# A change to a kernel

A Trainium2 kernel in raw Bass. Each change is traced through the code before it is run; then its result is given, and at the end why.

## The inputs

From the reference program:

~~~python
D_MODEL = 2048
BATCH = 1
SEQ = 256
DEPTH = 1
MIX_WIDTH = D_MODEL
POOL_WIDTH = MIX_WIDTH // 2
RWKV_WIDTH = MIX_WIDTH - POOL_WIDTH
POOL_WINDOWS = (2, 4, 8, 16)
N_POOL_GROUPS = len(POOL_WINDOWS)
POOL_GROUP = POOL_WIDTH // N_POOL_GROUPS
HEAD_SIZE = 64
N_RWKV_HEADS = RWKV_WIDTH // HEAD_SIZE
D_DECAY_LORA = 64
D_AAA_LORA = 64
D_MV_LORA = 32
D_GATE_LORA = 160
D_FF = 4 * D_MODEL
D_PLE = 256
NORM_EPS = 1e-6
GN_EPS = 64e-5
SHIFT_WIDTH = 3 * RWKV_WIDTH + D_DECAY_LORA + D_AAA_LORA + D_GATE_LORA
IN_WIDTH = POOL_WIDTH + SHIFT_WIDTH
GLA_HEADS = 4
GLA_DK = D_MODEL // 16
GLA_DV = D_MODEL // 8
GLA_GATE_RANK = 16
GLA_GATE_TAU = 16.0
GLA_CHUNK = 64
CONV_WIDTH = 4
NSA_HEADS = 8
NSA_KV_HEADS = 2
NSA_GROUP = NSA_HEADS // NSA_KV_HEADS
NSA_HEAD_DIM = 128
CMP_BLOCK = 32
CMP_STRIDE = 16
CMP_HIDDEN = 128
SEL_BLOCK = 64
SEL_TOPK = 16
WINDOW = 512
Q_BLOCK = 128
D_FF_2 = -(-8 * D_MODEL // (3 * 256)) * 256
EPS = 1e-6
NEG = -1e30
GLA_QK = GLA_HEADS * GLA_DK
def setup_inputs(seed=0):
    out = dict(first_inputs(seed))
    for name, value in second_inputs(seed + 1).items():
        if name != "x":
            out[name + "_2"] = value
    return out
def setup_inputs(seed=0):
    import zlib
    import numpy as np
    out = dict(_drawn_inputs(seed))
    spreads = {}
    factors = {'attn_norm': 3.089,
     'k_k': 6.054,
     'gn_g': 6.863,
     'gn_b': 6.575,
     'mlp_norm': 2.685,
     'ple_norm': 174.383,
     'attn_norm_g_2': 4.241,
     'gla_gate_w2_2': 3.24,
     'gla_gate_b_2': 64.0,
     'gla_norm_g_2': 6.719,
     'nsa_q_norm_g_2': 8.0,
     'nsa_kc_norm_g_2': 200.0,
     'nsa_ks_norm_g_2': 26.646,
     'nsa_kw_norm_g_2': 23.585,
     'cmp_k_pos_2': 8.0,
     'cmp_v_pos_2': 22.983,
     'ffn_norm_g_2': 12.669}
    for name, (base, spread) in spreads.items():
        noise = np.random.default_rng([zlib.crc32(name.encode()), seed]).standard_normal(out[name].shape)
        drawn = base * np.exp(spread * noise) if base else spread * noise
        out[name] = __import__('jax').numpy.asarray(drawn.astype(out[name].dtype))
    for name, factor in factors.items():
        out[name] = (out[name] * factor).astype(out[name].dtype)
    return out
~~~

## The kernel

This version passes the check below. Parts that the changes do not touch are left out, as marked.

~~~python
from contextlib import ExitStack
import numpy as np
import concourse.bass as bass
from concourse import mybir
F32 = mybir.dt.float32
ALU = mybir.AluOpType
ACT = mybir.ActivationFunctionType
AX = mybir.AxisListType.X
P = 128
T = 256
TT = T // P
D = 2048
KT = D // P
CW = 512
# ... lines 15 to 35 left out
    j = np.arange(C)[None, :]
    c = {}
    c["ident"] = np.eye(P)
    c["ones"] = np.ones((P, P))
    c["tri"] = np.concatenate([q < j, q <= j], 1)
    c["levels"] = np.concatenate([((q // b) % 2 == 1) & (j // b == q // b - 1) for b in LEVELS], 1)
    c["level1"] = (j % 2 == 1) & (q == j - 1)
    c["eye64"] = q == j
    c["headones"] = (p // C) == (np.arange(P)[None, :] // C)
    c["keep"] = np.broadcast_to(np.arange(T)[None, :] % C != 0, (P, T))
    t16 = np.arange(16)
    c["invcnt"] = np.broadcast_to(
        np.concatenate([1.0 / np.minimum(t16 + 1, w) for w in (2, 4, 8, 16)])[None, :], (P, 64))
    s = np.arange(P)[None, :]
    c["causal"] = np.concatenate([np.zeros((P, P)), np.where(s > p, NEG, 0.0)], 1)
    end = np.arange(NB)[None, :] * CST + CB - 1
    seen = np.concatenate([end <= p + P * t for t in range(TT)], 1)
    c["cmpseen"] = seen
    c["cmpbias"] = np.where(seen, 0.0, NEG)
    c["glamask"] = GDK ** -0.5 * np.concatenate(
        [((q // w) % 2 == 0) & (j // w == q // w + 1) for w in GLA_HALF] + [q == j], 1)
    return {k: np.asarray(v, np.float32) for k, v in c.items()}
CONST_AT = {}
def pack_constants():
    parts, at = constants(), 0
    for k, v in parts.items():
        CONST_AT[k] = (at, v.shape[1])
        at += v.shape[1]
    return np.ascontiguousarray(np.concatenate(list(parts.values()), 1))
ROWS = [[("attn_norm", 16), ("mlp_norm", 16), ("ple_norm", 16), ("attn_norm_g_2", 16), ("ffn_norm_g_2", 16),
         ("mu_shift", 26), ("mu_tail", 1), ("pool_scale", 8), ("w0", 8)],
        [("a0", 8), ("k_k", 8), ("k_a", 8), ("r_k", 8), ("gla_conv_w_2", 64), ("gla_gate_b_2", 4),
         ("gla_norm_g_2", 2), ("nsa_q_norm_g_2", 1), ("nsa_kc_norm_g_2", 1), ("nsa_ks_norm_g_2", 1),
         ("nsa_kw_norm_g_2", 1), ("gn_g", 8), ("gn_b", 8)]]
COL = {}
for _t, _rows in enumerate(ROWS):
    _at = P * _t
    for _n, _r in _rows:
        COL[_n] = _at
        _at += _r
    assert _at <= P * (_t + 1)
SIGNALS = """
    w_used const_loaded zeroed rows_loaded norm_turned waup_loaded gup_loaded y_ready x_loaded sum_step
    out_stored w_low x_low rms_placed side_turned z_copied x1_low in_low head_sums wa_ready kk_squared head_acts
    rkr_ready bk_ready bk_copied bk_turned ar_ready score_masked score_ready dt_ready d_turned d_ready d_added
    dt_added f_ready f_masked df_ready dft_ready shifted v_turned v_placed at_placed s_placed0 s_placed1
    zc_ready zc_copied u_ready u_placed0 u_placed1 s_ready pool_ready y_copied gate_copied yn_ready yn_turned
    ffn1_relu ffn1_low ptok_loaded side_copied pproj_loaded proj_ready groups_read half_used sw_loaded low_rank
    gw2_loaded silu_qk lb_in level_ready gsc_masked gsc_ready gv_turned gkv_copied gsc_summed gs_step o_copied
    go_ready gs_ready gqk_ready gk_turned gv_ready pos_loaded xc_ready on_ready on_turned nsq_ready k_sums
    hid_ready cmp_ready nk_ready on_read sc_read sc_ready kc_squared cs_read cs_ready att_out pt_copied
    prob_ready pt_ready pt_used gla_low ffn2_silu ffn2_mul ffn2_low act_step norm_mean norm_root
    w_high x0_loaded x1_loaded n1_dve n1_act x1_high in_high wag_shifted lc_ready sd_ready gn_var gn_root
    pool_out mixed_high mixed conv_done la_soft gd_ready gexp_ready level_diff level_exp gout_ready
    k_var k_root gla_high max_ready exp_done att_high dve_step x_high bonus_done ffn1_high fing_loaded
    wag_loaded0 wag_loaded1 glamask_loaded ffn2_high pool_step w_loaded0 w_loaded1 w_loaded2 w_loaded3
    chunk_summed chunk_scaled rs_ready rb_turned ffn2_scaled lr_ready
"""
def build(nc, inp, consts, out):
    ctx = ExitStack()
    places = {}
    def sbuf(name, shape, *r32_places):
        t = ctx.enter_context(nc.sbuf_tensor(name, shape, F32))
        at = nc.sbuf_base - 4 * int(np.prod(shape[1:]))
        places[name] = [(c, n, nc.alloc_sbuf_tensor_at(f"{name}_r{c}", [P, n], mybir.dt.float32r, offset=at + 4 * c))
                        for c, n in r32_places]
        return t
    def r32(ap, early=False):
        end = ap.offset + sum((n - 1) * step for step, n in list(ap.ap)[1:])
        known = places[ap.tensor.name]
        if ap.tensor.name == "arena":
            known = known[-EARLY:] if early else known[:-EARLY]
        for c, n, t in known:
            if c <= ap.offset and end < c + n:
                return bass.AP(tensor=t, offset=ap.offset - c, ap=[[n, P]] + [list(d) for d in ap.ap][1:])
    def high_of(ap, early=False):
        return r32(ap, early).bitcast(F32)
    xs = sbuf("xs", [P, TT, D])
    actT = sbuf("actT", [P, KT, T], (0, KT * T))
    ring = sbuf("ring", [P, 2, KT * CW], *((2048 * j, 2048) for j in range(8)))
    GLAMASK_AT = CONST_AT["glamask"][0]
    cst = sbuf("cst", [P, GLAMASK_AT])
# ... lines 118 to 126 stand in the diff
    R32_AT += [(SWL_AT, 56 * KT)]
    R32_AT += [(at // 8 * 8, n + 8) for at, n in ((Z_AT, 2048), (GA_AT, 2048))]
    EARLY = 2
    arena = sbuf("arena", [P, NA], *R32_AT)
    PS = ctx.enter_context(nc.psum_tensor("PS", [P, 8, 512], F32))
    S = {n: ctx.enter_context(nc.semaphore(n)) for n in SIGNALS.split()}
    def con(name):
        at, n = CONST_AT[name]
        return cst[:, at:at + n]
    def col(name, i=0):
        return pcol[:, COL[name] + i:COL[name] + i + 1]
    def split(v, dims):
        if len(dims) == 2:
            return v.rearrange("p (a b) -> p a b", a=dims[0])
        if len(dims) == 3:
            return v.rearrange("p (a b c) -> p a b c", a=dims[0], b=dims[1])
        if len(dims) == 4:
            return v.rearrange("p (a b c d) -> p a b c d", a=dims[0], b=dims[1], c=dims[2])
        return v
    def area(at, *dims):
        n = int(np.prod(dims))
        assert at + n <= NA, (at, dims)
        return split(arena[:, at:at + n], dims)
    def over(ap, n):
        return ap.unsqueeze(1).broadcast_to([ap.shape[0], n, ap.shape[1]])
    def along(ap, n):
        return ap.unsqueeze(len(ap.shape)).broadcast_to(list(ap.shape) + [n])
    ident, tri, eye64 = con("ident"), con("tri"), con("eye64")
    pair = [PS[:, 0:2, :], PS[:, 2:4, :]]
    def half(g):
        return pair[g].rearrange("p b (f t) -> p (b f) t", f=2)
    def out_rows(g):
        return pair[g].rearrange("p b (h t) -> p h b t", h=2)
    def by_half(a):
        return a.rearrange("p (h b) t -> p h b t", h=2)
    def unit_at(s, j):
        return ring[:, s, 2048 * j:2048 * (j + 1)]
    def half_at(s, q):
        return ring[:, s, 1024 * q:1024 * (q + 1)]
    def slot(s):
        return ring[:, s, :].rearrange("p (k n) -> p k n", k=KT)
    LO, HI = slice(0, C), slice(C, P)
    HALF = [LO, HI]
    ss, ms, sq, rs = (small[:, 2 * i:2 * i + 2] for i in range(4))
    gnm, gnv, gns = (small[:, 8 + 16 * i:24 + 16 * i] for i in range(3))
    ZW = T + 1
    Z = area(0, 27, ZW)
    zr, zk, zv = (Z[:, 8 * i:8 * i + 8, 1:ZW] for i in range(3))
    B = 27 * ZW
    tmp1, tmp2, lw, ga, kk = (area(B + 2048 * i, HM, T) for i in range(5))
    AR_AT = B + 5 * 2048
    AR = area(AR_AT, HM, NCH, P)
    BK = area(AR_AT + 4096, HM, NCH, P)
    SD_AT = AR_AT + 8192
    PEND = area(SD_AT + 512, HM, NCH)
    ZSB = area(SD_AT + 544, HM, C)
    prow = area(AR_AT + 5120, 2, P)
    wag = area(AR_AT, KT, 288)
    G = area(B, HM, 2, NCH, P)
    DTi = area(AR_AT + 4096, HM, NCH, C)
    Di = area(AR_AT + 6144, HM, NCH, C)
    Fi = area(B + 4 * 2048, HM, NCH, C)
    UVa = [area(AR_AT + 6144, 2, HM, 2, C), area(B + 4 * 2048, 2, HM, 2, C)]
    def UV(c):
        return UVa[c // 2][:, c % 2]
    xflat = xs[:, :, :].rearrange("p a b -> p (a b)")
    XH1, XL1 = ([unit_at(0, 2 * i + h).rearrange("p (k t) -> p k t", k=8) for h in range(2)] for i in range(2))
    HI_ZV, HI_GA, HI_A, HI_B = area(Z_AT, 2048), area(GA_AT, 2048), *(
        actT[:, 8 * h:8 * h + 8, :].rearrange("p k t -> p (k t)") for h in range(2))
    def high_at(u):
        if u < 2:
            return (HI_ZV, HI_GA)[u]
        return (HI_A, HI_B, HI_ZV)[(u - 2) % 3] if u < 16 else (HI_A, HI_B)[u % 2]
    def high_free(u):
        return 0 if u < 2 else 4 if u < 4 else u + 2 if 4 < u < 16 else 5 if u == 4 else u + 3
    omu = small[:, 8:32]
    VM = area(AR_AT + 4096, HM, T)
    INV = (2, 3, 0, 1)
    def pool_bank(q):
        return 6 + q % 2 if q < 5 else 3
    def BKtok(c):
        v = area(8 * ZW + c * 1024, 1024) if c < 2 else xflat[:, 0:RW]
        return v.rearrange("p (m j) -> p m j", m=HM)
    bonus = zr
    Ytok = area(16 * ZW, TT, RW)
    waup = xflat[:, 0:RW]
    PW = T + 16
    ZP = xflat[:, RW:RW + HM * PW].rearrange("p (m t) -> p m t", m=HM)
    PB = [xflat[:, RW + HM * PW + i * PW:RW + HM * PW + (i + 1) * PW] for i in range(2)]
    SD = [area(SD_AT, HM, C), ring[:, 1, 0:HM * C].rearrange("p (m i) -> p m i", m=HM)]
    DIF = VM
    GT = area(B + 2048, HM, T)
    XN1 = area(B, TT, D)
    gain1 = small[:, 64:80]
    RB1 = area(AR_AT + 5632, T)
    chunk_sums = small[:, 56:64].rearrange("p (t c) -> p t c", t=TT)
    gain4 = small[:, 64:80]
    scaled_sums = small[:, 80:88].rearrange("p (t c) -> p t c", t=TT)
    rs_fin, rs_n4, rs_sq, rs_gate, rs_n5, scaled_ss = (small[:, 88 + 2 * i:90 + 2 * i] for i in range(6))
    SQ_AT = 26000
    square_out = area(SQ_AT, CW)
    diagonal = area(SQ_AT, TT, P)
    RB = con("levels")[:, 0:T]
    frow = area(25088, P)[0:16]
    arow = frow
    gup, gup2 = ring[:, 1, 2048:3072], ring[0:32, 1, 3072:4096]
    poolw = ring[:, 1, 4096:6144].rearrange("p (q n) -> p q n", q=8)
    def high_home(n, i, j):
        at = 0
        if N_F1 <= n < N_GATE:
# ... lines 237 to 248 stand in the diff
    XH = area(XH_AT, KT, T)
    HTH, HTL = area(HTH_AT, KT, T), area(HTL_AT, KT, T)
    RQ = [area(8240 + 1024 * b, 4, T) for b in range(2)]
    pproj = area(8240, 4, 2, CW)
    ptok = area(AR_AT + 8192, TT, 256)
    pT = area(AR_AT + 8192, 2, T)
    fing = area(8240, 4, CW)
    TOK = {"n2": (HTH, HTL), "n3": (HTH, HTL), "n4": (XH, actT), "n5": (XH, HTL)}
    GC = 16 * (T + 3)
    ZG = area(0, 16, T + 3)
    LB = area(0, GH, T)
    WD = [area(1024 + 1024 * i, GH, T) for i in range(2)]
    Q1 = area(3072, GH, T)
    VTOK = area(0, TT, RW)
    KTOK = area(2048, TT, GH, GDK)
    GOQ = area(HTL_AT, 16, T)
    CV = area(GC + 4096, 16, T)
    OT = area(GC + 4096, TT, RW)
    XC = [area(10288 + 992 * i, CB, 31) for i in range(2)]
    actf = actT[:, :, :].rearrange("p k t -> p (k t)")
    gate_sb = split(actf[:, 3072:4096], (TT, CW))
    LRG, gates = area(16432, T), area(16688, TT, 24)
    LR = LRG[0:16]
    MX, SM, WT = (area(16736 + 48 * i, TT, 3, NH) for i in range(3))
    QSQ, KSQ = area(HTL_AT, 8, T), area(GC + 4096, 4, T)
    RK = area(GC + 5120, 2, 2 * T)
    NK = area(20992, 8, T)
    VSW = area(23040, 2, TT, 256)
    SWM = 56
    SWH, SW = area(24064, KT, SWM), area(SWL_AT, KT, SWM)
    SCT, SCTMP = area(24064, GH, TT, C), area(24576, 512)
    glamask = area(25088, len(GLA_HALF) + 1, C)
    GW2 = area(26000, 512)[0:16]
    K4 = area(25536, GH, T)
    GS = area(25536, GH, GDV)
    GDEC = small[:, 8:8 + GH * NCH].rearrange("p (h c) -> p h c", h=GH)
    CW2 = [area(24576 + 128 * i, P) for i in range(2)]
    PTAB = [area(24832 + 128 * i, P)[0:CB] for i in range(2)]
    HB = [area(25088 + 2 * i, 2) for i in range(2)]
    HID = [area(25092 + 30 * i, 2 * NB) for i in range(2)]
    KCMP = area(25152, 2 * NB)
    KCSQ = area(25182, 2 * NB)
    QKG = area(25212, 3)
    QRS, RSP = area(25215, TT, NH), area(25231, TT, NH)
    VCMP = area(24064, KVH, DH)[0:NB]
    PCM = area(24320, TT, NH, NB)
    PSW = [area(HIW_AT, 2, NH, P), area(XH_AT, 2, NH, T)]
    PTR = [area(8240 + 512 * i, 512) for i in range(4)]
    PTC = [area(10288 + 512 * i, 512)[0:NB] for i in range(4)]
    PT_BANKS = (2, 3, 6, 7)
    SOFTMAX = [(0, 0), (0, 1), (1, 0), (1, 1), (0, 2), (1, 2)]
    HIO = [area(at, 1024) for at in (18944, 19968, HTL_AT, HTL_AT + 1024)]
    first_sums = [PS[:, 4:6, :], PS[:, 6:8, :], PS[:, 4:6, :], PS[:, 4:6, :]]
    XH2 = HTH
    W = {n: a[0] if n not in ("final_norm", "x", "p") else a for n, a in inp.items()}
    W_final = inp["final_norm"]
    xin, xout = (a.rearrange("o (t p) d -> p (o t) d", p=P) for a in (inp["x"], out))
    def wcols(name, c0, n=CW, k0=0, nk=KT):
        return W[name].rearrange("(k p) n -> p k n", p=P)[:, k0:k0 + nk, c0:c0 + n]
    N_WAG, N_KRV, N_POOL, N_SMALL, N_OUT, N_F1, N_GATE = 0, 1, 7, 9, 10, 14, 46
    N_GLA, N_KCVC, N_KSVS, N_KWVW, N_GOQ, N_CMP, N_OUT2, N_REST2, N_F2, N_END = 50, 54, 55, 56, 57, 61, 62, 64, 66, 104
    F1_PARTS = 4
    F2_PARTS, F2_GROUPS = 3, 3
    F2_LAST = FF2 // CW - F2_PARTS * F2_GROUPS
    F2_N = 2 * F2_GROUPS + 4
    UNITS = {4: (0, 1, 2, 3), 3: (0, 1, 2), 2: (0, 2)}
    def used(n, i=None, per=2, unit=4):
        v = 4 * n + unit
        return v if i is None else i * (4 * per) + v
    def split_count(n, j, i=None, per=2):
        v = 4 * (n - N_OUT if n < N_KCVC else n - N_REST2 + N_KCVC - N_OUT) + j + 1
        if n > N_KCVC:
            v += 8 * (N_CMP - N_KCVC + N_REST2 - N_OUT2) + 1
        return v if i is None else i * (4 * per) + v
    def half_count(n, q):
        return 4 * (N_KCVC - N_OUT) + 8 * (n - N_KCVC - (n > N_CMP)) + (n > N_KCVC) + q + 1
    NARROW = half_count(N_KCVC, 7) + 1
    def counts(units, j):
        q = units.index(j)
        return (units[q + 1] if q + 1 < len(units) else 4) - j
# ... lines 329 to 336 left out
    def _(sp):
        def load(n, dsts, srcs, i=None, per=2):
            for h in range(2):
                if n >= 2:
                    whole = n - 2 in (N_POOL, N_POOL + 1, N_SMALL)
                    sp.wait_ge(S["w_used"], used(n - 2, i, per, 4 if whole else 2 * (h + 1)))
                sp.dma_start(dsts[h], srcs[h]).then_inc(S[f"w_loaded{2 * (n % 2) + h}"], 16)
        def k_halves(n, name, c0, nc=CW, k0=0, nk=KT // 2, i=None, per=2, step=0, k_step=0):
# ... lines 345 to 355 left out
        def column_halves(n, name, c0, i=None, per=2, step=0):
            w = W[name].rearrange("(k p) n -> p k n", p=P)
            dsts, srcs = [], []
            for h in range(2):
                at = c0 + h * CW // 2
                dsts.append(ring[:, n % 2, 4096 * h:4096 * (h + 1)].rearrange("p (k n) -> p k n", k=KT))
# ... lines 362 to 374 left out
        for t, rows in enumerate(ROWS):
            at = 0
            for name, n in rows:
# ... lines 378 to 380 left out
                elif name == "mu_tail":
                    dst, src = prow[at:at + 1, t, 0:32], W["mu_shift"][26 * P:].unsqueeze(0)
                elif name == "r_k":
                    src = W["r_k"].rearrange("(r e) c -> r (e c)", e=2)
                elif name == "gla_conv_w_2":
# ... lines 386 to 390 left out
        def unit_load(n, j):
            if n > N_KRV:
                sp.wait_ge(S["w_used"], used(n - 1, unit=j + 1))
# ... lines 394 to 399 left out
            sp.dma_start(unit_at(1, j).rearrange("p (k n) -> p k n", k=8 if n < N_POOL else KT), src)\
# ... lines 401 to 403 left out
        sp.wait_ge(S["norm_turned"], KT // 2)
# ... lines 405 to 410 left out
        sp.wait_ge(S["w_used"], used(N_POOL + 1, unit=2))
        sp.dma_start(gup, W["g_up"][0:P]).then_inc(S["gup_loaded"], 16)
        sp.dma_start(gup2, W["g_up"][P:]).then_inc(S["gup_loaded"], 16)
        sp.wait_ge(S["w_used"], used(N_POOL + 1, unit=3))
# ... lines 415 to 417 left out
        sp.wait_ge(S["w_used"], used(N_SMALL))
# ... lines 419 to 421 left out
        for i in range(F1_PARTS):
            for c in range(4):
                column_halves(N_F1 + c, "w_ffn_up", CW * c, i, 8, 4 * CW)
            for g in range(4):
                k_halves(N_F1 + 4 + g, "w_ffn_down", CW * g, i=i, per=8, k_step=KT)
        load_loop(N_GATE, 4, "w_ple_gate", 0)
        for i in range(2):
            for j in range(2):
                column_halves(N_GLA + j, "w_in_2", j * CW, i, step=2 * CW)
        for n in range(N_KCVC, N_GOQ):
            column_halves(n, "w_in_2", 4112 + CW * (n - N_KCVC))
# ... lines 433 to 440 left out
        def ffn2_part(n, c0, groups, i=None):
            for m in range(groups):
                for j, name in enumerate(("w_gate_2", "w_up_2")):
                    column_halves(n + 2 * m + j, name, c0 + m * CW, i, F2_N, F2_GROUPS * CW)
            for g in range(4):
                k_halves(n + 2 * groups + g, "w_down_2", CW * g, k0=c0 // P, nk=(8, 4) if groups == 3 else 4,
                         i=i, per=F2_N, k_step=4 * F2_GROUPS)
        for i in range(F2_PARTS):
            ffn2_part(N_F2, 0, F2_GROUPS, i)
        ffn2_part(N_F2 + F2_PARTS * F2_N, F2_PARTS * F2_GROUPS * CW, F2_LAST)
# ... lines 451 to 455 left out
    def _(pe):
# ... lines 457 to 460 left out
        def rows_out(n, dst, m, k_tiles=KT, f0=0):
# ... lines 462 to 473 left out
        def split_rows(n, g, tokens, i=None, per=2, fresh=None):
            xh, xl = tokens
            for j in range(4):
# ... lines 477 to 481 left out
                for f in range(2):
                    for k in range(8):
# ... lines 484 to 486 left out
                        mm = three(pair[g][:, f, h * T:(h + 1) * T], (wh[:, k, c], wl[:, k, c]),
                                   (xh[:, k0 + k, :], xl[:, k0 + k, :]), k0 + k == 0, k0 + k == KT - 1)
# ... lines 489 to 518 left out
        def first_tokens():
            pe.wait_ge(S["const_loaded"], 32)
            pe.transpose(PS[:, 7, 0:16], arow, ident[0:16, 0:16]).then_inc(S["side_turned"], 1)
            for j in range(KT // 2):
# ... lines 523 to 537 left out
        def narrow(f, n):
            for k in range(KT):
# ... lines 540 to 544 left out
                mm = pe.matmul(half(0)[0:n, f, :], wag[:, k, f * P:f * P + n], actT[:, k, :], start=(k == 0), stop=(k == KT - 1))
# ... lines 546 to 554 left out
        def split_kr(n):
            pe.wait_ge(S["z_copied"], n)
            for j in range(4):
# ... lines 558 to 563 left out
                for f in range(2):
                    for k in range(8):
                        c = slice(f * P, (f + 1) * P)
                        mm = three(pair[n % 2][:, f, h * T:(h + 1) * T], (wh[:, k, c], wl[:, k, c]),
                                   (XH1[j % 2][:, k, :], XL1[j % 2][:, k, :]), k0 + k == 0, k0 + k == KT - 1, True)
# ... lines 569 to 612 left out
        def pool_tile(q, half):
            u = 24 + q
            if half == 0:
# ... lines 616 to 618 left out
                elif q != 5:
                    pe.wait_ge(S["z_copied"], 7 + q if q < 5 else 8 + q)
            wh, wl = (a.rearrange("p (k n) -> p k n", k=KT) for a in (high_at(u), unit_at(1, q % 4)))
            for k in range(8 * half, 8 * half + 8):
                mm = three(PS[:, pool_bank(q), 0:T], (wh[:, k, :], wl[:, k, :]),
                           (XH1[half][:, k - 8 * half, :], XL1[half][:, k - 8 * half, :]), k == 0, k == KT - 1, True)
# ... lines 625 to 796 left out
        for c in range(4):
            pe.wait_ge(S["sum_step"], SUM["gate"] + c - 1)
            split_tokens(N_GATE + c, pair[c % 2], lambda k: gh[:, k, :], lambda k: gl[:, k, :],
# ... lines 800 to 802 left out
        for c in range(4):
# ... lines 804 to 806 left out
            split_rows(N_GLA + c, c % 2, TOK["n4"], fresh="n4" if c == 0 else None)
            if c == 0:
                factors_over_rows(1)
        def half_unit(n, q):
# ... lines 811 to 814 left out
            for f in range(2):
                c = slice(f * P, (f + 1) * P)
                for k in range(4):
                    dst, x = pair[g][:, f, h * T:(h + 1) * T], (XH[:, k0 + k, :], actT[:, k0 + k, :])
                    first, last = k0 + k == 0, k0 + k == KT - 1
# ... lines 820 to 824 left out
        for n in range(N_KCVC, N_GOQ):
            pe.wait_ge(S["groups_read"], 7 + n - N_KCVC)
            for q in range(8):
                half_unit(n, q)
            if n == N_KSVS:
                pe.wait_ge(S["w_low"], NARROW)
                for k in range(KT):
                    mm = three(PS[0:SWM, 4, 0:T], (SWH[:, k, :], SW[:, k, :]), (XH[:, k, :], actT[:, k, :]),
                               k == 0, k == KT - 1)
# ... lines 834 to 1053 left out
        for c in range(4):
# ... lines 1055 to 1057 left out
            for j in (2 * (c % 2), 2 * (c % 2) + 1):
                pe.wait_ge(S["w_low"], split_count(n, j))
                wh, wl = (a.rearrange("p (k n) -> p k n", k=4) for a in (high_home(n, i, j), unit_at(n % 2, j)))
                for k in range(4):
                    for t in range(TT):
                        x, tok = 8 + j % 2 * 4 + k, slice(t * P, (t + 1) * P)
                        mm = three(pair[c % 2][:, t, :], (XH2[:, x, tok], actT[:, x, tok]), (wh[:, k, :], wl[:, k, :]),
                                   x == 8, x == KT - 1)
# ... lines 1066 to 1068 left out
        def ffn2_part(n, groups, silus, sums, i=None, per=F2_N):
# ... lines 1070 to 1072 left out
            for m in range(groups):
                if m == 0:
                    pe.wait_ge(S["sum_step"], at(sums - 1, 4))
                else:
                    pe.wait_ge(S["ffn2_scaled"], at(silus + m, F2_GROUPS))
# ... lines 1078 to 1082 left out
                else:
                    pe.wait_ge(S["ffn2_mul"], at(silus + m, F2_GROUPS))
                split_rows(n + 2 * m + 1, 1, TOK["n5"], i, per)
            for g in range(4):
                if g < 2:
                    pe.wait_ge(S["ffn2_scaled" if g == 0 else "ffn2_mul"], at(silus + groups, F2_GROUPS))
                else:
                    pe.wait_ge(S["sum_step"], at(sums + g - 1, 4))
                split_tokens(n + 2 * groups + g, pair[g % 2], lambda k: HTH[:, k, :], lambda k: actT[:, k, :], i, per, units,
                             (lambda q: pe.wait_ge(S["ffn2_low"], at(silus + q + 1, F2_GROUPS))) if g == 0 else None)
        for i in range(F2_PARTS):
            ffn2_part(N_F2, F2_GROUPS, 0, SUM["ffn2"], i)
        ffn2_part(N_F2 + F2_PARTS * F2_N, F2_LAST, F2_PARTS * F2_GROUPS, SUM["ffn2"] + 4 * F2_PARTS)
    @block.scalar
    def _(act):
# ... lines 1098 to 1119 left out
        def tokens_high(p, gain, c):
            banks = 2 if p == "n4" else 4
            for j in (2 * c, 2 * c + 1):
                act.wait_ge(S["norm_turned"], KT // 2 * NORMS[p] + j + 1)
# ... lines 1124 to 1131 left out
        def high(n, js, i=None, per=2, units=UNITS[4], free=False):
            for j in js:
# ... lines 1134 to 1136 left out
                if not free:
                    act.wait_ge(S["w_used"], used(n - 1, i, per, min(j + 2, 4) if n == N_GLA else j + 1))
# ... lines 1139 to 1142 left out
        for j in range(1, KT // 2, 2):
# ... lines 1144 to 1171 left out
        def z_out(n):
            act.wait_ge(S["w_used"], used(n))
# ... lines 1174 to 1223 left out
        def pool_in(q):
            act.wait_ge(S["w_used"], used(N_POOL + q // 4, unit=q % 4 + 1))
# ... lines 1226 to 1255 left out
            copy(r32(XH[:, 4 * q:4 * q + 4, :]), actT[:, 4 * q:4 * q + 4, :]).then_inc(S["mixed_high"], 1)
        def pool_scaled(h):
            act.wait_ge(S["w_used"], used(N_SMALL, unit=1 + 3 * h))
            for m in range(4 * h, 4 * h + 4):
                copy(actT[:, m, :], PS[:, m // 2, m % 2 * T:(m % 2 + 1) * T], col("pool_scale", m)).then_inc(S["pool_out"], 1)
            act.wait_ge(S["pool_out"], 4 * h + 4)
            mixer_high(h)
        def gate_out(h):
            act.wait_ge(S["w_used"], used(N_SMALL, unit=2 + h))
            copy(GT[:, 4 * h:4 * h + 4, :].rearrange("p m t -> p (m t)"), banks4[:, 1024 * h:1024 * (h + 1)])\
                .then_inc(S["gate_copied"], 1)
        for c in range(NCH):
            act.wait_ge(S["u_ready"], c + 1)
            copy(UV(c)[LO, :, 0, :], PS[LO, 1, :].rearrange("p (m i) -> p m i", m=HM)).then_inc(S["u_placed0"], 1)
            if c < 3:
                pool_in(5 + c)
            if c < NCH - 1:
                act.wait_ge(S["sd_ready"], c + 1)
                copy(UV(c + 1)[LO, :, 0, :], SD[(c + 1) % 2][LO]).then_inc(S["s_placed0"], 1)
            if c == 0:
                high1(8, 3)
            if c < 2:
                place_v(c + 2)
            elif c == 2:
                group_root(0)
            if c % 2:
                t = c // 2
                act.wait_ge(S["y_ready"], c + 1)
                copy(Ytok[:, t, :].rearrange("p (m e i) -> p e m i", m=HM, e=2),
                     PS[:, 4 + 2 * t:6 + 2 * t, :].rearrange("p e (m i) -> p e m i", m=HM)).then_inc(S["y_copied"], 1)
        high(N_OUT, (0,), free=True)
        pool_scaled(0)
        group_root(1)
        high(N_OUT, (1,), free=True)
        gate_out(0)
        high(N_OUT, (2,), free=True)
        gate_out(1)
        pool_scaled(1)
        for h in range(2):
            act.wait_ge(S["mixed"], h + 1)
            mixer_high(2 + h)
        for c in range(4):
            high(N_OUT + c, (3,))
            if c:
                norm_chunk("n2", "mlp_norm", c - 1)
            high(N_OUT + c + 1, (0, 1, 2))
        for i in range(F1_PARTS):
            for c in range(8):
                n = N_F1 + c
                high(n, (3,), i, 8)
                if i == c == 0:
                    norm_chunk("n2", "mlp_norm", 3)
                    root("n2")
                if i == F1_PARTS - 1:
                    if c == 0:
                        act.wait_ge(S["side_turned"], 3)
                        copy(pT.rearrange("p k t -> p (k t)"), PS[:, 4, :]).then_inc(S["side_copied"], 1)
                    if c > 4:
                        norm_chunk("n3", "ple_norm", c - 5)
                high(n + 1, (0, 1, 2), i, 8)
                if c < 4:
                    act.wait_ge(S["w_used"], used(n, i, 8))
                    act.activation(by_half(RQ[c % 2]), out_rows(c % 2), ACT.Relu).then_inc(S["ffn1_relu"], 1)
        for c in range(4):
            n = N_GATE + c
            high(n, (3,))
            if c == 0:
                norm_chunk("n3", "ple_norm", 3)
                root("n3")
            else:
                norm_chunk("n4", None, c - 1)
            high(n + 1, (0, 1, 2))
            act.wait_ge(S["w_used"], used(n))
            act.wait_ge(S["rs_ready"], 2)
            act.wait_ge(S["sum_step"], SUM["gate"] + c)
            for t in range(TT):
                ins = act.activation(gate_sb[:, t], pair[c % 2][:, t], ACT.Sigmoid, scale=rs_gate[:, t:t + 1])
            ins.then_inc(S["groups_read"], 1)
        def high_half(n, *qs):
            for q in qs:
# ... lines 1336 to 1342 stand in the diff
                    act.wait_ge(S["half_used"], 4 * (n - N_KCVC) + (q - 4) // 2 + 1)
                copy(r32(HIH[q % 4]), half_at(n % 2, q)).then_inc(S["w_high"], 1)
        for c in range(4):
            n = N_GLA + c
            high(n, (3,))
            if c == 0:
                norm_chunk("n4", None, 3)
                for q in range(4):
                    scaled_squares(q)
                root("n4")
                root("scaled")
            if c < 3:
                high(n + 1, (0, 1, 2))
            else:
                high_half(n + 1, 0, 1, 2, 3)
        def values_out(n):
            act.wait_ge(S["groups_read"], 10 + n - N_KSVS)
            for t in range(TT):
                ins = copy(VSW[:, n - N_KSVS, t], pair[n % 2][:, t, T:2 * T], rs_n4[:, t:t + 1])
            ins.then_inc(S["side_copied"], 1)
        def level_exps(*levels):
            for n in levels:
                act.wait_ge(S["level_diff"], n + 1)
                act.activation(WD[n % 2], WD[n % 2], ACT.Exp, scale=1 / GTAU).then_inc(S["level_exp"], 1)
        g0, g1, g2, g3 = range(N_GOQ, N_GOQ + 4)
        high_half(N_KCVC, 4, 5, 6, 7)
        act.wait_ge(S["sw_loaded"], 32)
        act.wait_ge(S["zeroed"], 4)
        act.wait_ge(S["w_used"], used(N_GLA + 3))
        copy(r32(SWH), SW).then_inc(S["w_high"], 1)
        high_half(N_KSVS, 0, 1, 2, 3, 4, 5, 6, 7)
        high_half(N_KWVW, 0, 1, 2, 3, 4)
        values_out(N_KSVS)
        high_half(N_KWVW, 5, 6)
        act.wait_ge(S["conv_done"], 1)
        act.activation(CV[:, 0:8, :], CV[:, 0:8, :], ACT.Silu).then_inc(S["silu_qk"], 1)
        high_half(N_KWVW, 7)
        high_half(g0, 0, 1, 2, 3)
        values_out(N_KWVW)
        high_half(g0, 4)
        act.wait_ge(S["lb_in"], 1)
        link(act.activation(Q1, LB, ACT.Abs))
        link(act.activation(Q1, Q1, ACT.Exp, scale=-1.0))
        act.activation(Q1, Q1, ACT.Ln, bias=1.0).then_inc(S["la_soft"], 1)
        high_half(g0, 5)
        act.wait_ge(S["low_rank"], 3)
        act.activation(gates.rearrange("p t j -> p (t j)"), PS[:, 5, 0:48], ACT.Sigmoid).then_inc(S["side_copied"], 1)
        high_half(g0, 6)
        act.wait_ge(S["conv_done"], 2)
        act.activation(CV[:, 8:16, :], CV[:, 8:16, :], ACT.Silu).then_inc(S["gv_ready"], 1)
        high_half(g0, 7)
        act.wait_ge(S["gd_ready"], 1)
        lbc = LB.rearrange("p h (c j) -> p h c j", c=NCH)
        act.activation(Q1, LB, ACT.Exp, scale=1 / GTAU)
        act.activation(K4, K4, ACT.Exp, scale=1 / GTAU)
        act.activation(GDEC, lbc[:, :, :, C - 1], ACT.Exp, scale=1 / GTAU).then_inc(S["gexp_ready"], 1)
        level_exps(0)
        high_half(g1, 0)
        level_exps(1)
        high_half(g1, 1, 2, 3, 4, 5)
        level_exps(2, 3)
        high_half(g1, 6, 7)
        high_half(g2, 0, 1)
        level_exps(4, 5)
        high_half(g2, 2, 3, 4, 5, 6, 7)
        high_half(g3, 0, 1)
        act.wait_ge(S["k_var"], 1)
        act.activation(RK, RK, ACT.Sqrt).then_inc(S["k_root"], 1)
        act.wait_ge(S["k_var"], 2)
        act.activation(QRS, QRS, ACT.Sqrt).then_inc(S["k_root"], 1)
        high_half(g3, 2, 3)
        def v_copy(t):
            act.wait_ge(S["gv_turned"], t + 1)
            copy(VTOK[:, t, :], PS[:, 4 + 2 * t:6 + 2 * t, :].rearrange("p b n -> p (b n)")).then_inc(S["gkv_copied"], 1)
        def o_copy(t):
            act.wait_ge(S["go_ready"], 2 * t + 2)
            copy(OT[:, t, :], PS[:, 4:6, :].rearrange("p b n -> p (b n)")).then_inc(S["o_copied"], 1)
        act.wait_ge(S["gk_turned"], 1)
        copy(KTOK.rearrange("p t h d -> p (t h d)"), PS[:, 6:8, :].rearrange("p b n -> p (b n)")).then_inc(S["gkv_copied"], 1)
        v_copy(0)
# ... lines 1423 to 1430 left out
        def o_root(t):
            act.wait_ge(S["gn_var"], TT + t + 1)
            act.activation(small[:, 32:36], small[:, 28:32], ACT.Sqrt).then_inc(S["gn_root"], 1)
        def high_first(*qs):
            for q in qs:
# ... lines 1436 to 1438 left out
                if q < 2:
                    act.wait_ge(S["w_used"], used(N_GOQ + 3))
                elif q < 4:
                    act.wait_ge(S["on_read"], 4)
                elif q % 2:
                    act.wait_ge(S["w_used"], 4 * N_OUT2 + (q - 4) // 2 + 1)
                else:
                    act.wait_ge(S["half_used"], 4 * (N_CMP - N_KCVC) + (q - 4) // 2 + 1)
# ... lines 1447 to 1467 left out
        act.wait_ge(S["w_used"], used(N_CMP))
# ... lines 1469 to 1509 left out
        act.wait_ge(S["w_used"], used(N_OUT2 + 1, unit=3))
        high(N_REST2, (1, 2, 3), free=True)
        for c in range(4):
# ... lines 1513 to 1516 left out
            elif c == 2:
                high(N_F2, (0, 1))
        high(N_F2, (2,))
        def ffn2_part(n0, groups, i=None, last=False):
            plan = [UNITS[4]] * (2 * groups) + [UNITS[groups]] * 4 + [UNITS[4]]
            for c, (units, after) in enumerate(zip(plan, plan[1:])):
                n = n0 + c
                high(n, units[-1:], i, F2_N, units)
# ... lines 1525 to 1527 left out
                if not (last and c == len(plan) - 2):
                    high(n + 1, after[:-1], i, F2_N, after)
                if c < 2 * groups and c % 2 == 0:
                    act.wait_ge(S["ffn2_scaled"], (i * F2_GROUPS if i is not None else F2_PARTS * F2_GROUPS) + c // 2 + 1)
                    act.activation(RQ[0], RQ[0], ACT.Silu).then_inc(S["ffn2_silu"], 1)
        for i in range(F2_PARTS):
            ffn2_part(N_F2, F2_GROUPS, i)
        ffn2_part(N_F2 + F2_PARTS * F2_N, F2_LAST, last=True)
    @block.vector
    def _(v):
# ... lines 1538 to 1577 left out
        def add_out(w, g, at, by=None):
# ... lines 1579 to 1590 left out
        for j in range(0, KT // 2, 2):
# ... lines 1592 to 1619 left out
        v.wait_ge(S["w_used"], used(N_WAG))
# ... lines 1621 to 1720 left out
        for lv in range(len(LEVELS)):
# ... lines 1722 to 1733 left out
            elif lv in (1, 3):
# ... lines 1735 to 1754 left out
        for c in range(NCH):
# ... lines 1756 to 1761 left out
            elif c == 2:
# ... lines 1763 to 1798 left out
        for c in range(4):
# ... lines 1800 to 1803 left out
            add_out(used(N_OUT + c), c % 2, columns(c))
        for i in range(F1_PARTS):
            for c in range(8):
# ... lines 1807 to 1812 left out
                if i == F1_PARTS - 1:
                    if c == 4:
                        v.wait_ge(S["side_turned"], 3)
                        g4 = COL["attn_norm_g_2"]
                        v.tensor_tensor(gain4, PS[:, 5, 0:16], pcol[:, g4:g4 + KT], ALU.mult).then_inc(S["rs_ready"], 1)
# ... lines 1818 to 1824 left out
                if c >= 4:
                    add_out(used(n, i, 8), c % 2, columns(c - 4), rs_sq)
        def scale_residual(c):
            v.wait_ge(S["fing_loaded"], 16)
            v.wait_ge(S["norm_turned"], KT // 2 * NORMS["n4"] + 2 * c + 2)
# ... lines 1830 to 1832 left out
        for c in range(4):
            n, r = N_GATE + c, xs[:, :, columns(c)]
# ... lines 1835 to 1861 left out
        def group_out(c):
            n = N_GLA + c
            v.wait_ge(S["w_used"], used(n))
# ... lines 1865 to 1867 left out
        for c in range(4):
            n = N_GLA + c
# ... lines 1870 to 1886 left out
            elif c < 3:
                low(n + 1, (0, 1, 2))
            else:
                low_half(N_KCVC, 0, 1, 2, 3)
# ... lines 1891 to 1894 left out
        def keys_out(n):
            v.wait_ge(S["w_used"], used(n))
            if n == N_KCVC:
# ... lines 1898 to 1929 left out
        def gate_query(c):
            v.wait_ge(S["w_used"], used(N_GOQ + c))
# ... lines 1932 to 1947 left out
        low_half(N_KCVC, 4, 5, 6, 7)
# ... lines 1949 to 1951 left out
        keys_out(N_KCVC)
# ... lines 1953 to 2033 left out
        om, ov, osq = small[:, 24:28], small[:, 28:32], small[:, 32:36]
        oj = area(XH_AT + 2048, GH, GDV)
# ... lines 2036 to 2173 left out
        for c in range(4):
# ... lines 2175 to 2178 left out
            elif c == 2:
# ... lines 2180 to 2182 left out
        def ffn2_part(n0, groups, muls, i=None, last=False):
            def at(x):
                return x if i is None else i * F2_GROUPS + x
            plan = [UNITS[4]] * (2 * groups) + [UNITS[groups]] * 4 + [UNITS[4]]
            for c, (units, after) in enumerate(zip(plan, plan[1:])):
                n = n0 + c
                low(n, units[-1:], i, F2_N, units)
# ... lines 2190 to 2198 left out
                if not (last and c == len(plan) - 2):
                    low(n + 1, after[:-1], i, F2_N, after)
                if c < 2 * groups and c % 2 == 0:
                    if i == c == 0:
                        copy_rows(3)
                    v.wait_ge(S["w_used"], used(n, i, F2_N))
                    times_rows(by_half(RQ[0]), out_rows(0)).then_inc(S["ffn2_scaled"], 1)
                elif c < 2 * groups:
                    v.wait_ge(S["w_used"], used(n, i, F2_N))
                    v.wait_ge(S["ffn2_silu"], at(muls + c // 2 + 1))
                    v.tensor_tensor(by_half(RQ[1]), out_rows(1), by_half(RQ[0]), ALU.mult).then_inc(S["ffn2_mul"], 1)
                elif c >= 2 * groups:
                    g = c - 2 * groups
                    add_out(used(n, i, F2_N), g % 2, columns(g), rs_n5)
        for i in range(F2_PARTS):
            ffn2_part(N_F2, F2_GROUPS, 0, i)
        ffn2_part(N_F2 + F2_PARTS * F2_N, F2_LAST, F2_PARTS * F2_GROUPS, last=True)
    @block.gpsimd
    def _(pool):
# ... lines 2218 to 2225 left out
        pool.wait_ge(S["w_used"], used(N_KRV + 3))
# ... lines 2227 to 2267 left out
        pool.wait_ge(S["w_used"], used(N_GLA - 1))
# ... lines 2269 to 2292 left out
        for i in range(F2_PARTS):
            for m in range(F2_GROUPS):
                pool.wait_ge(S["ffn2_mul"], i * F2_GROUPS + (m + 1))
                pool.tensor_tensor(r32(HTH[:, 4 * m:4 * m + 4]), RQ[1], one, ALU.mult).then_inc(S["ffn2_high"], 1)
        for m in range(F2_LAST):
            pool.wait_ge(S["ffn2_mul"], F2_PARTS * F2_GROUPS + m + 1)
# ... lines 2299 to 2321 left out
~~~

## The check

Each version is built for the chip and then run in the instruction-level simulator with its race detector on. The run must end, and the outputs must be finite and agree with the reference within bounds. A version can fail by a data race, a semaphore race, a deadlock, NaN or inf, wrong values, a read of memory that it has not written, or a refusal by the build. The simulator fills memory that was never written with NaN and refuses most reads of bytes that still belong to an earlier tile.

## Change 1, to the kernel above

~~~diff
--- before.py
+++ after.py
@@ -118,9 +118,9 @@
     pcol = sbuf("pcol", [P, 2 * P])
     small = sbuf("small", [P, 132])
     NA = 26560
-    HIW_AT, XH_AT, HTH_AT, HTL_AT = 16896, 12336, 0, 4144
-    WIDE_AT = 16448
-    R32_AT = [(WIDE_AT, 8640)] + [(at, KT * T) for at in (XH_AT, HTH_AT, HTL_AT)]
+    HIW_AT, XH_AT, HTH_AT, HTL_AT = 16896, 12332, 12, 4140
+    WIDE_AT, GLAW_AT = 16448, 16768
+    R32_AT = [(WIDE_AT, 8640)] + [(at // 8 * 8, KT * T + 8) for at in (XH_AT, HTH_AT, HTL_AT)]
     Z_AT = 16 * (T + 1)
     GA_AT, A_AT = 27 * (T + 1) + 3 * 2048, 27 * (T + 1) + 5 * 2048
     SWL_AT = 25088
@@ -237,12 +237,19 @@
             c = (i or 0) * 8 + n - N_F1
             part, q = c // 8, 4 * (c % 4) + j
             if part < F1_PARTS:
-                at = (4 * q, 4 * ((5 * q + 3) % 16), 4 * q + 2, 4 * ((7 * q + 1) % 16) + 1)[part]
+                at = (4 * q, 4 * q + 2, 4 * ((5 * q + 3) % 16), 60 if c % 8 < 4 else 52)[part]
+            else:
+                at = 4 * j
         elif n >= N_F2:
             c = (i or 0) * F2_N + n - N_F2
             part, q = c // F2_N, 4 * (c % F2_N) + j
-            at = (4 * (q % 16), 4 * ((5 * q + 3) % 16), 4 * (q % 16) + 2, 4 * ((7 * q + 1) % 16) + 1)[part]
-        elif not N_GATE <= n < N_GLA:
+            upper = c % F2_N < 2 * (F2_GROUPS if part < F2_PARTS else F2_LAST)
+            at = (60 if upper else 12, 4 * (q % 16), 4 * (q % 16) + 2, 4 * ((5 * q + 3) % 16))[part]
+        elif N_GLA <= n < N_KCVC:
+            return area(GLAW_AT + 2080 * j + 2 * (4 * (n - N_GLA) + j), 2048)
+        elif N_GATE <= n < N_GLA:
+            at = 4 * (4 * (n - N_GATE) + j)
+        else:
             return area(HIW_AT + 2048 * j, 2048)
         return area(WIDE_AT + 2112 * j + at, 2048)
     HIH = [area(HIW_AT + 1024 * j, 1024) for j in range(4)]
@@ -1336,7 +1343,7 @@
                 if q % 4 == 0:
                     act.wait_ge(S[f"w_loaded{2 * (n % 2) + q // 4}"], 16 * (n // 2 + 4))
                 if n == N_KCVC and q < 4:
-                    act.wait_ge(S["w_used"], used(n - 1, unit=q // 2 + 1))
+                    act.wait_ge(S["w_used"], used(n - 1, unit=min(q // 2 + 1 + q % 2, 4)))
                 elif q % 2:
                     act.wait_ge(S["w_used"], 4 * n + (q - 4) // 2 + 1)
                 else:
~~~

### Trace

1. The diff, hunk by hunk.
 - Hunk 1: `XH_AT` 12336 -> 12332, `HTH_AT` 0 -> 12, `HTL_AT` 4144 -> 4140; new `GLAW_AT` = 16768; the float32r places of these three areas start at `at // 8 * 8` and are 8 elements longer.
 - Hunk 2: `high_home` gives other offsets inside the wide region for F1, gate and F2 weights, and a new home at `GLAW_AT + 2080*j + ...` for the GLA weights.
 - Hunk 3: the wait on `w_used` in `high_half` for `N_KCVC`, q < 4, becomes `unit=min(q // 2 + 1 + q % 2, 4)`.

2. Do the float32r places still contain the areas? XH is 12332..16428 in place 12328..16432. HTH is 12..4108 in 8..4112. HTL is 4140..8236 in 4136..8240. All are contained. `EARLY` takes the last two places, which hunk 1 does not reorder. This closes.

3. F1, gate and F2 homes: does any unit leave the region or touch its neighbour? The largest `at` is 62 (`4*q + 2`, q = 15). For j = 3 the end is 16448 + 6336 + 62 + 2048 = 24894, below 25088. The stride 2112 leaves 64 free elements, so unit j never reaches a unit j+1 of the same scheme.

4. Is a unit written and read under the same home across the loop ends? After the last F1 trip (i = 3, c = 7), `high(n + 1, (0, 1, 2), i, 8)` has n+1 = 22, so c = 32, part = 4 and `at = 4*j`. The PE reads it as `N_GATE` = 46, where `at = 4*(4*0 + j) = 4*j`. They agree. For i = 0, c = 7 the count is 8 on both sides. For F2, i = 2 and n+1 = N_F2+10 gives c = 30, the same as `N_F2 + 30` without i. This closes.

5. OUT to F1: F1 unit j occupies 16448+2116j .. 18496+2116j. OUT unit j+1 starts at 18944+2048j; for j = 2 that is 23040 against an end of 22728. The wait for unit j+1 consumed units suffices. F2 part 0 with `at = 60` ends at 18556+2112j; for j = 2 that is 22780, again below 23040. Both close.

6. Gate to GLA: the first GLA units start at 16768+2082j and end at 18816+2082j. Gate unit j+1 of the last gate group starts near 18560+2112j, so GLA unit j overlaps it. The wait `min(j + 2, 4) if n == N_GLA` requires units j and j+1 to be used: 2, 3, 4, 4. This closes. Inside GLA, `2*(4*m + j)` is at most 30 and the stride is 2080, so unit j of one group does not meet unit j+1 of another. The last end is 16768+6240+30+2048 = 25086, below 25088.

7. GLA to KCVC: with m = 3 the units are 16792..18840, 18874..20922, 20956..23004, 23038..25086. `HIH` for q = 0..3 is 16896..17920, 17920..18944, 18944..19968, 19968..20992. These touch unit 0; units 0 and 1; unit 1; units 1 and 2. The new wait gives 1, 2, 2, 3. Hunk 3 matches this exactly and closes.

8. Which other areas were laid against the old addresses? `GC = 16 * (T + 3)` = 4144, and `CV = area(GC + 4096, 16, T)` is 8240..12336. It does not depend on `XH_AT`. XH formerly started at 12336, exactly at the end of CV. It now starts at 12332, so `CV[:, 15, 252:256]` and `XH[:, 0, 0:4]` are the same 16 bytes on each partition.

9. Are they alive together? `TOK["n4"]` is `(XH, actT)`, and `half_unit` reads `(XH[:, k0 + k, :], actT[:, k0 + k, :])`, whose first k-tile (`k0 + k == 0`) is `XH[:, 0, :]`. It does so for N_KCVC..N_KWVW in the printed loop. ACT prepares the same kind of halves for g0 to g3 through `high_half`, so the token operand is wanted through N_GOQ + 3; the PE lines of that phase are left out. Meanwhile ACT, between `high_half(g0, 6)` and `high_half(g0, 7)`, waits `conv_done` >= 2 and runs `act.activation(CV[:, 8:16, :], CV[:, 8:16, :], ACT.Silu)`. That writes all of tile 15, including its last four columns, so it writes XH's first four tokens.

10. Does anything order that write after the matmuls? The wait before the activation is on `conv_done`, a count for the convolution. Preceding `high_half` calls wait on loads and on use of earlier ring or home halves, not on completion of g0's own matmuls. With g0's units 0..6 prepared, the PE may be reading `XH[:, 0, :]` for a g0 half that has k-tile 0 while ACT writes it. The TensorE queue being in order does not order it against ACT. The convolution that produces tile 15 of CV must also write those bytes before the Silu; its lines are left out. The PE's wait of `groups_read` before KSVS does not cover the convolution of tile 15 either.

11. Could the overlap be harmless because XH has finished by then? No: the g1, g2 and g3 halves are prepared after this Silu, and they multiply the same normed tokens. Even with perfect ordering, tokens 0..3 of feature tile 0 would hold Silu outputs in the high part. On a chip wrong values would follow if the race were absent.

12. Other neighbours. `PTC[3]` is 11824..12336 and `PSW[1]` starts at `XH_AT`, so they also share four elements on the partitions of PTC. `pproj` is 8240..12336 and meets the n4 XH written around the gate phase; its reads are left out. `ZG` is 0..4144 and `GOQ` now starts at 4140, sharing four elements; the convolution's order against `gate_query` is left out. HTH's end, 4108, stays below `Ytok` at 4112, and HTL's end, 8236, stays below 8240.

13. Weighing: the weight-home arithmetic and the altered wait hold. The address move does not. CV and XH share four columns while CV is written by ACT and the PE still needs XH, and no printed wait makes them exclusive. The race detector is expected to report this, or the earlier `pproj` overlap, before outputs are compared. Wrong values rank second, should unseen waits happen to order every pair. The forecast is a data race in SBUF.

Verdict before the run: it fails with a data race (chance of passing: 6 in 100).

### Result

The version failed with a data race.

~~~text
RaceCondition: Single-core race (core 0)
WRITE(arena) without proper synchronization with prior op READ(arena_r12328_59) which is PE instruction #7764, but this WRITE is only synchronized with PE instructions through #7762. The current op is SDMA packets on SWDGE queue 0 (qPoolDynamic) engines 0,1,2,3,4,5,6,7,8,9,10,11,12,13,14,15 (#3 on engine 0).
Prior Instruction I-8706 :  PE Matmult out=[dt.float32@PS_set:[[4096, 128], [1, 512]]] in=[dt.float32r@ring_r0_50_set:[[2048, 128], [1, 512]], dt.float32r@arena_r12328_59_set+4:[[4104, 128], [1, 128]]] start_tensor_calc=False stop_tensor_calc=False tile_size=(128, 128) tile_position=(0, 0) 
Current Instruction I-22329 :  PL DMACopy out=[dt.float32@arena_set+8752:[[26560, 128], [1024, 4], [1, 512]]] in=[dt.float32@in_w_ple_proj_set+262144:[[512, 512], [1, 1], [1, 512]]] queue=qPoolDynamic mode=Copy oob_is_err=True cce_op=AluOpType.bypass single_packet=False ant_dge_precooked=False  update:S[pproj_loaded]+=16
~~~

## Trying a fix

Step 12 found it: the write at 8752 is `pproj[:, :, 1]`, whose last run is 11824..12336; the read, `arena_r12328` plus 4, is `XH[:, 0]` from 12332. `XH_AT` must reach 12336, which also clears `CV`, `OT` and `PTC[3]`; otherwise each neighbour would have to move.

~~~diff
--- before.py
+++ after.py
@@ -119,5 +119,5 @@
     small = sbuf("small", [P, 132])
     NA = 26560
-    HIW_AT, XH_AT, HTH_AT, HTL_AT = 16896, 12332, 12, 4140
+    HIW_AT, XH_AT, HTH_AT, HTL_AT = 16896, 12336, 12, 4140
     WIDE_AT, GLAW_AT = 16448, 16768
     R32_AT = [(WIDE_AT, 8640)] + [(at // 8 * 8, KT * T + 8) for at in (XH_AT, HTH_AT, HTL_AT)]
~~~

`XH` becomes 12336..16432, between `pproj`, `CV` and `PTC[3]` below and `LRG` above; its float32r place 12336..16440 contains it. The new weight homes and wait stay. `GOQ` still shares 4140..4144 with `ZG`, but `gate_query` waits for g0's use, which follows ACT's `conv_done` wait, so that pair is likely ordered. The main risk is a left-out line tied to the moved `HTH_AT` or `HTL_AT`. Chance of passing: 82 in 100.

The patched version passed the check.

The run confirms that moving `XH` above `pproj` removes the reported race; the patched version was not run on a chip. The patch cures the fault by separating the bytes and gives up only the change's new `XH_AT`. The try's "clears `CV`, `OT`" is wrong for `OT`: it is 8240..10288 and never met `XH`. Its "must" is too strict for the reported pair alone: a wait of the `pproj` load for that read would also order the pair, though this was not run. `ZG` and `GOQ` still share 4140..4144; their order was called likely, from left-out lines.

## Why change 1 failed

The deciding rule comes from the message: a DMA's write must be synchronized with an earlier PE read of the same bytes. Before the change no wait was needed here, because the two buffers only met end to end; their disjoint addresses protected them. The Trainium skill, under "Trainium Architecture — The Big Picture", calls unsynced concurrent access a real hazard, so a chip could multiply projection weights in place of the first four columns of `XH[:, 0]`. How often that would happen was not measured.

The trace in hindsight. The root, `XH_AT` dropping below 12336, was reached in step 8, but steps 9 to 11 and 13 put another pair first. The reported overlap, `pproj` with XH, appears in step 12 and only as the second candidate in step 13.

Step 10: "not on completion of g0's own matmuls" is false. For q >= 4 the printed waits, `4 * n + (q - 4) // 2 + 1` on `w_used` and `4 * (n - N_KCVC) + (q - 4) // 2 + 1` on `half_used`, count halves of the same group n, so `high_half(g0, 4)` to `high_half(g0, 6)` do wait for early g0 halves. They do not wait for half 4 or later ones, so they do not show the Silu to be ordered after all of g0's reads.

Step 12: "meets the n4 XH written around the gate phase". The reported conflict is with an earlier PE read of XH. It is likely in the F1 down projection: `pproj` also lies over `RQ`, whose last F1 use comes after the output projection. The PE lines and Pool's wait are left out.

Steps 9 to 12 rest partly on left-out PE and convolution lines. Whether the CV/XH and PTC/PSW overlaps would have failed by themselves was not run; the patched version has neither.

To carry over. When a buffer's base moves by even a few elements in a hand-laid arena, recompute every area that the new range can reach at either end, including areas with hard-coded starts such as `pproj`. Then check that waits order each pair that now overlaps, against earlier readers as well as later ones; two areas whose contents are needed at the same time must not share bytes at all.
